# Hybrid block: bidirectional mLSTM heads, Fourier mixing, gated merge, residual norm

A Trainium2 kernel in Tile, and a series of changes to it. Each change is traced through the code, then its result is given.

The kernel streams weight units by DMA through three `raw` slots and splits each into high and low F32R parts, which three TensorE matmuls (`mm3`, or the same three written out) multiply and accumulate in PSUM. A 16-step loop projects the channels into `xm[i]`, runs `conv` for `xc[i]`, and collects the gate rows in `gate_ps` with `gate_mm`, using `w_gate` that `fold_gates` builds from the `grep` tiles. Four heads then use the gate rows to weight score blocks, after which a merge, a DFT stage and the output projection follow. SBUF tiles share single-slot tags such as `sa4` or `vblk`, and PSUM tiles share four `acc` and four `wk` banks. Tile orders all engines by data dependences and by these slots, which pass from tile to tile in the order of first writes in the code.

## The inputs

The reference program's inputs, by name, type and shape:

~~~text
x: float32 [1, 512, 1024]
norm_w: float32 [1, 1024]
w_in: float32 [1, 1024, 10240]
w_fourier: float32 [1, 1024, 1024]
conv_w: float32 [1, 5, 2048]
conv_b: float32 [1, 2048]
w_q: float32 [1, 512, 4, 4]
w_k: float32 [1, 512, 4, 4]
w_v: float32 [1, 512, 4, 4]
w_igate_fwd: float32 [1, 6144, 4]
b_igate_fwd: float32 [1, 4]
w_fgate_fwd: float32 [1, 6144, 4]
b_fgate_fwd: float32 [1, 4]
w_igate_bwd: float32 [1, 6144, 4]
b_igate_bwd: float32 [1, 4]
w_fgate_bwd: float32 [1, 6144, 4]
b_fgate_bwd: float32 [1, 4]
hnorm_w: float32 [1, 2048]
skip_w: float32 [1, 2048]
w_mlstm: float32 [1, 2048, 1024]
w_out: float32 [1, 1024, 1024]
final_norm_w: float32 [1024]
~~~

## The kernel

This version passes the check below.

~~~python
from contextlib import ExitStack
import concourse.bass as bass
import concourse.tile as tile
from concourse import mybir
from concourse._compat import with_exitstack
F32 = mybir.dt.float32
F32R = mybir.dt.float32r
AF = mybir.ActivationFunctionType
ALU = mybir.AluOpType
AX = mybir.AxisListType
S = 512
D = 1024
P = 128
NH = 4
EPS = 1e-6
NRAW = 3
NWARM = 10
FROM_PSUM = 8
Z_FIRST = 2
Z_EARLY = 3
Z_FILL = 1
O_POOL = (0, 1, 2, 3)
Z_POOL = (0, 1)
CONV0 = 3
CLAG = 5
GP0 = 3
FOLD_AT = 3
XML0 = 2
GLAG = 4
def XML_ENG(gp, ve, i):
    return gp if i >= XML0 else ve
UNORM = 4
V_NW, V_CB, V_CW, V_HN, V_SK = 0, 8, 24, 104, 120
V_WQ, V_WV, V_WK, V_WKR, V_END = 136, 200, 264, 328, 584
C_ID, C_MASK, C_BSEL, C_SEL, C_END = 0, 128, 160, 168, 296
F_CC, F_ST, F_ROW, F_END = 0, 514, 1026, 1155
@with_exitstack
def hybrid_block(ctx: ExitStack, tc, xT, xn, units, vecs, gates, gbias, consts, dft, fnw, out):
    nc = tc.nc
    te, ve, se, gp = nc.tensor, nc.vector, nc.scalar, nc.gpsimd
    top = ctx.enter_context(tc.tile_pool(name="top", bufs=1))
    ps = ctx.enter_context(tc.tile_pool(name="ps", bufs=4, space=bass.MemoryType.PSUM))
    count = [0]
    def tl(tag, shape, dtype=F32, bufs=1):
        count[0] += 1
        return top.tile(shape, dtype, tag=tag, name=f"{tag}_{count[0]}", bufs=bufs)
    def bank(tag, cols=512, rows=P):
        count[0] += 1
        return ps.tile([rows, cols], F32, tag=tag, name=f"{tag}_{count[0]}", bufs=4)
    def t2k(dtype=F32, cols=S):
        return tl("t2k", [P, cols], dtype, bufs=3)
    def hi_of(dst, src, scale=1.0):
        se.activation(dst, src, AF.Copy, scale=scale)
    def lo_of(eng, dst, src, hi):
        eng.tensor_tensor(out=dst, in0=src, in1=hi.bitcast(F32), op=ALU.subtract)
    def mm3(acc, wh, wl, xh, xl, start, stop):
        te.matmul(acc, wh, xh, start=start, stop=False)
        te.matmul(acc, wh, xl, start=False, stop=False)
        te.matmul(acc, wl, xh, start=False, stop=stop)
    nunits = units.shape[0]
    raws, split = {}, {}
    state = {"raw": 0, "split": 0, "next": 0}
    def fetch():
        i = state["raw"]
        if i < nunits:
            raws[i] = tl("raw", [P, 1024], bufs=NRAW)
            nc.sync.dma_start(raws[i], units[i])
            state["raw"] += 1
    def raw_unit(i):
        while state["raw"] <= i:
            fetch()
        return raws.pop(i)
    def prepare(eng=None):
        i = state["split"]
        if i < nunits - 8:
            r = raw_unit(i)
            hi = tl("whi", [P, 1024], F32R, bufs=2)
            lo = tl("wlo", [P, 1024], F32R, bufs=2)
            hi_of(hi, r)
            lo_of(eng or ve, lo, r, hi)
            split[i] = (hi, lo)
            state["split"] += 1
            fetch()
    def unit(eng=None, ahead=1):
        i = state["next"]
        while state["split"] < min(i + 1 + ahead, nunits - 8):
            prepare(eng)
        state["next"] += 1
        return split.pop(i)
    ones = tl("ones", [P, P])
    gp.memset(ones, 1.0)
    mhalf = tl("mhalf", [P, 1])
    gp.memset(mhalf, -0.5)
    warm = tl("warm", [P, 1])
    se.activation(warm, mhalf, AF.Silu)
    junk = bank("wk")
    for n in range(NWARM):
        te.matmul(junk[:, 0:P], ones, ones, start=True, stop=True)
    vc = tl("vecs", [P, V_WKR])
    def col(o):
        return vc[:, o : o + 1]
    xt2 = [tl(t, [P, 2, S]) for t in ("so0", "so1", "sz0", "sz1")]
    xt = [xt2[k // 2][:, k % 2, :] for k in range(8)]
    nc.sync.dma_start(vc[:, 0:8], vecs[:, 0:8])
    nc.sync.dma_start(xt[0], xT[0])
    raws[0] = tl("raw", [P, 1024], bufs=NRAW)
    state["raw"] = state["split"] = 1
    split[0] = (tl("whi", [P, 1024], F32R, bufs=2), tl("wlo", [P, 1024], F32R, bufs=2))
    for n in range(2):
        hs = slice(n * S, (n + 1) * S)
        nc.sync.dma_start(raws[0][:, hs], units[0][:, hs])
        hi_of(split[0][0][:, hs], raws[0][:, hs])
        lo_of(ve, split[0][1][:, hs], raws[0][:, hs], split[0][0][:, hs])
    for k in range(1, 8):
        nc.sync.dma_start(xt[k], xT[k])
    fetch()
    nc.sync.dma_start(vc[:, 8:V_WKR], vecs[:, 8:V_WKR])
    wkr = tl("a_col", [P, 16, 4, 4])
    nc.sync.dma_start(wkr, vecs[:, V_WKR:V_END].rearrange("p (i c d) -> p i c d", i=16, c=4))
    ident_c = tl("consts", [P, C_END])
    nc.sync.dma_start(ident_c, consts)
    ident = ident_c[:, C_ID : C_ID + P]
    mask = ident_c[:, C_MASK : C_MASK + 32]
    grep = {}
    for n, t in enumerate(("sa5", "sb5", "sa6", "sb6", "sa7", "sb7")):
        j, half = n // 2, n % 2
        grep[j, half] = tl(t, [P, 8, 16, 4])
        nc.sync.dma_start(grep[j, half], gates[:, j, 8 * half : 8 * half + 8].rearrange("p i (g d) -> p i g d", d=4))
    fetch()
    h_hi = [tl(f"hhi{k}", [P, 2, S], F32R) for k in range(4)]
    h_lo = [tl(f"hlo{k}", [P, 2, S], F32R) for k in range(4)]
    def hv(t, k):
        return t[k // 2][:, k % 2, :]
    def wview(name):
        return vc[:, name : name + 64].rearrange("p (i d) -> p i d", i=16)
    xw_hi = [tl(f"sa{8 + k}", [P, S], F32R) for k in range(8)]
    xw_lo = [tl(f"sb{8 + k}", [P, S], F32R) for k in range(8)]
    for k in range(8):
        hi_of(xw_hi[k], xt[k], scale=col(V_NW + k))
        ve.scalar_tensor_tensor(out=xw_lo[k], in0=xt[k], scalar=col(V_NW + k), in1=xw_hi[k].bitcast(F32),
                                op0=ALU.mult, op1=ALU.subtract)
    sqs = []
    for g in range(2):
        part = []
        for k in range(4):
            sq = tl(f"{('sa', 'sb')[g]}{k}", [P, S])
            if g == 0:
                gp.tensor_tensor(out=sq, in0=xt[k], in1=xt[k], op=ALU.mult)
            else:
                se.activation(sq, xt[4 + k], AF.Square)
            part.append(sq)
        for k in range(1, 4):
            (gp, ve)[g].tensor_tensor(out=part[0], in0=part[0], in1=part[k], op=ALU.add)
        sqs.append(part[0])
    w_gate = [tl(f"wf{j}", [P, 16, 32], F32R) for j in range(2)]
    m4 = tl("m4", [P, 16, 4])
    prod = tl("em_r", [P, 16, 4, 4])
    ve.tensor_tensor(out=prod, in0=wkr, in1=wview(V_WQ).unsqueeze(2).to_broadcast([P, 16, 4, 4]), op=ALU.mult)
    ve.tensor_reduce(out=m4, in_=prod, axis=AX.X, op=ALU.add)
    ve.tensor_scalar(out=m4, in0=m4, scalar1=float(512.0 ** -0.5), scalar2=None, op0=ALU.mult)
    def fold_gates():
        folds = [tl("sa4", [P, 2, 16, 16]), tl("sb4", [P, 1, 16, 16])]
        for j, off in enumerate((V_WQ, V_WK, V_WV)):
            dst = folds[j // 2][:, j % 2]
            for half in range(2):
                hs = slice(8 * half, 8 * half + 8)
                g = grep[j, half]
                gp.tensor_tensor(out=g, in0=g, in1=wview(off)[:, hs].unsqueeze(2).to_broadcast([P, 8, 16, 4]), op=ALU.mult)
                ve.tensor_reduce(out=dst[:, hs, :], in_=g, axis=AX.X, op=ALU.add)
        f = folds[0]
        ve.tensor_tensor(out=f[:, 0], in0=f[:, 0], in1=f[:, 1], op=ALU.add)
        for j in range(2):
            src = folds[j][:, 0]
            se.activation(w_gate[j][:, :, 0:16], src, AF.Copy)
            ve.tensor_tensor(out=w_gate[j][:, :, 16:32], in0=src, in1=w_gate[j][:, :, 0:16].bitcast(F32), op=ALU.subtract)
    gate_ps = bank("wk", rows=32)
    pending = []
    xm, xc = {}, {}
    def gate_mm(item, last):
        i, ops = item
        n = 0
        for j, (h, l) in enumerate(ops):
            for r in (h, l):
                te.matmul(gate_ps, w_gate[j][:, i, :], r, start=i == 0 and n == 0, stop=last and n == 3)
                n += 1
    rb = tl("vblk", [P, S])
    def norm_rows():
        ssq = bank("wk", cols=4)
        for b in range(4):
            for g in range(2):
                te.matmul(ssq[:, b : b + 1], sqs[g][:, b * P : (b + 1) * P], ones[:, 0:1], start=g == 0, stop=g == 1)
        rc = tl("rc", [P, 4])
        ve.tensor_scalar(out=rc, in0=ssq, scalar1=1.0 / D, scalar2=EPS, op0=ALU.mult, op1=ALU.add)
        gp.tensor_tensor(out=rc, in0=rc, in1=mhalf[:, 0:1].to_broadcast([P, 4]), op=ALU.pow)
        diag = tl("sa1", [P, 4, P])
        ve.tensor_tensor(out=diag, in0=ident.unsqueeze(1).to_broadcast([P, 4, P]),
                         in1=rc.unsqueeze(2).to_broadcast([P, 4, P]), op=ALU.mult)
        rbp = bank("wk")
        te.matmul(rbp, ones, diag.rearrange("p b c -> p (b c)"), start=True, stop=True)
        se.activation(rb, rbp, AF.Copy)
    def norm_h(ks):
        for k in ks:
            t = xt[k]
            gp.tensor_tensor(out=t, in0=t, in1=rb, op=ALU.mult)
            hi_of(hv(h_hi, k), t, scale=col(V_NW + k))
            ve.scalar_tensor_tensor(out=hv(h_lo, k), in0=t, scalar=col(V_NW + k), in1=hv(h_hi, k).bitcast(F32),
                                    op0=ALU.mult, op1=ALU.subtract)
    slots = ["phi", "plo", "vhi", "vlo"]
    def conv(i, src):
        cv = t2k()
        cw = [col(V_CW + 5 * i + k) for k in range(5)]
        se.activation(cv, src, AF.Identity, scale=cw[2], bias=col(V_CB + i))
        for k, o, s in ((0, slice(2, 512), slice(0, 510)), (1, slice(1, 512), slice(0, 511)),
                        (3, slice(0, 511), slice(1, 512)), (4, slice(0, 510), slice(2, 512))):
            ve.scalar_tensor_tensor(out=cv[:, o], in0=src[:, s], scalar=cw[k], in1=cv[:, o], op0=ALU.mult, op1=ALU.add)
        if i % 6 < 4:
            xmh, xml, xch, xcl = (tl(f"{slots[i % 6]}{n}", [P, S], F32R) for n in range(4))
        else:
            pr = [tl(f"{('so', 'sz')[i % 6 - 4]}{n}", [P, 2, S], F32R) for n in range(2)]
            xmh, xml, xch, xcl = pr[0][:, 0, :], pr[0][:, 1, :], pr[1][:, 0, :], pr[1][:, 1, :]
        hi_of(xmh, src)
        lo_of(XML_ENG(gp, ve, i), xml, xm[i], xmh)
        xc[i] = tl(f"sb{i}", [P, S])
        se.activation(xc[i], cv, AF.Silu)
        hi_of(xch, xc[i])
        lo_of(ve, xcl, xc[i], xch)
        pending.append((i, ((xch, xcl), (xmh, xml))))
    def proj(eng=None):
        wh, wl = unit(eng)
        acc = bank("acc")
        for k in range(8):
            ks = slice(k * P, (k + 1) * P)
            mm3(acc, wh[:, ks], wl[:, ks], hv(h_hi, k), hv(h_lo, k), k == 0, k == 7)
        return acc
    sz = []
    def z_unit(d):
        if not sz:
            z2 = [tl(f"sz{n}", [P, 2, S]) for n in range(2)]
            sz.extend(z2[n // 2][:, n % 2, :] for n in range(4))
        acc = proj(gp if d in Z_POOL else ve)
        se.activation(sz[d], acc, AF.Silu)
    late = []
    for i in range(16):
        wh, wl = unit(eng=gp if i >= GP0 else ve)
        acc = bank("acc")
        for k in range(8):
            ks = slice(k * P, (k + 1) * P)
            xh, xl = (xw_hi[k], xw_lo[k]) if i < UNORM else (hv(h_hi, k), hv(h_lo, k))
            mm3(acc, wh[:, ks], wl[:, ks], xh, xl, k == 0, k == 7)
        if i == 0:
            norm_rows()
        xm[i] = tl(f"sa{i}", [P, S])
        if i < UNORM:
            ve.tensor_tensor(out=xm[i], in0=acc, in1=rb, op=ALU.mult)
        else:
            se.activation(xm[i], acc, AF.Copy)
        if i in (1, 2):
            norm_h(range(4 * i - 4, 4 * i))
        if i == FOLD_AT:
            fold_gates()
        late.append((i, xm[i] if i < FROM_PSUM else acc))
        if i >= CONV0 and late:
            conv(*late.pop(0))
        while len(late) > CLAG:
            conv(*late.pop(0))
        if i >= FROM_PSUM - 1:
            while late:
                conv(*late.pop(0))
        while len(pending) > (GLAG if i < FROM_PSUM else 2):
            gate_mm(pending.pop(0), False)
    for d in range(Z_FIRST):
        z_unit(d)
    while pending:
        item = pending.pop(0)
        gate_mm(item, not pending)
    a_col = tl("a_col", [P, 4, 64])
    em_r = tl("em_r", [P, S], F32R)
    mx_r = tl("mx_r", [P, S], F32R)
    bsel = tl("bsel", [P, 8], F32R)
    def gate_chain():
        gb = tl("gb", [64, 2])
        nc.sync.dma_start(gb, gbias)
        graw = t2k()
        se.activation(graw[0:32, :], gate_ps, AF.Copy)
        spare = [tl(t, [64, 2, S]) for t in ("so0", "so1")]
        s0, s1, s2, s3 = spare[0][:, 0, :], spare[0][:, 1, :], spare[1][:, 0, :], spare[1][:, 1, :]
        s4, s5 = tl("wf2", [64, S]), tl("wf3", [64, S])
        ig, z, e, u, w = s0, s1, s2, s3, s4
        for j, t in enumerate((ig, z)):
            sp = bank("acc", rows=64)
            te.matmul(sp, ident_c[0:32, C_SEL + 64 * j : C_SEL + 64 * j + 64], graw[0:32, :], start=True, stop=True)
            se.activation(t[0:32, :], sp[0:32, :], AF.Identity, bias=gb[0:32, j : j + 1])
            se.activation(t[32:64, ::-1], sp[32:64, :], AF.Identity, bias=gb[32:64, j : j + 1])
        se.activation(e, z, AF.Abs)
        se.activation(e, e, AF.Exp, scale=-1.0)
        ve.tensor_scalar(out=u, in0=e, scalar1=1.0, scalar2=None, op0=ALU.add)
        ve.scalar_tensor_tensor(out=w, in0=u, scalar=-1.0, in1=e, op0=ALU.add, op1=ALU.subtract)
        se.activation(u, u, AF.Ln)
        ve.scalar_tensor_tensor(out=w, in0=z, scalar=0.0, in1=w, op0=ALU.min, op1=ALU.add)
        ve.tensor_tensor(out=w, in0=w, in1=u, op=ALU.subtract)
        fc = e
        ve.tensor_tensor_scan(out=fc, data0=ones[0:64, 0:1].to_broadcast([64, S]), data1=w, initial=0.0,
                              op0=ALU.mult, op1=ALU.add)
        a, mx = u, z
        ve.tensor_tensor(out=a, in0=ig, in1=fc, op=ALU.subtract)
        ve.tensor_tensor_scan(out=mx, data0=a, data1=a, initial=0.0, op0=ALU.max, op1=ALU.max)
        ve.tensor_tensor(out=fc, in0=fc, in1=mx, op=ALU.add)
        an, mxn, mn = s5, s0, s4
        for dst, srct in ((an, a), (mxn, mx), (mn, fc)):
            ve.tensor_copy(dst[0:32, :], srct[0:32, :])
            ve.tensor_copy(dst[32:64, ::-1], srct[32:64, :])
        for dst, srct in ((mx_r, mxn), (em_r, mn)):
            se.activation(dst[0:64, :], srct, AF.Copy)
            ve.tensor_tensor(out=dst[64:128, :], in0=srct, in1=dst[0:64, :].bitcast(F32), op=ALU.subtract)
        se.activation(bsel, ident_c[:, C_BSEL : C_BSEL + 8], AF.Copy)
        return an
    def gate_cols(an):
        tp = bank("acc", cols=256)
        for b in range(4):
            te.transpose(tp[:, b * 64 : (b + 1) * 64], an[:, b * P : (b + 1) * P], ident[0:64, 0:64])
        ve.tensor_copy(a_col.rearrange("p b r -> p (b r)"), tp)
    ones_r = tl("ones_r", [P, 1], F32R)
    se.activation(ones_r, ones[:, 0:1], AF.Copy)
    u_hi, u_lo = {}, {}
    rows = gate_chain()
    for h in range(NH):
        c0 = 4 * h
        mb = tl("t2k", [P, 4, 32, 4], bufs=3)
        vb = tl("vblk", [P, 4, 32, 4])
        mh = tl("mhi", [P, 4, P], F32R)
        ml = tl("mlo", [P, 4, P], F32R)
        mk = mask.unsqueeze(1).unsqueeze(3).to_broadcast([P, 4, 32, 4])
        gp.tensor_tensor(out=mb, in0=m4[:, c0 : c0 + 4, :].unsqueeze(2).to_broadcast([P, 4, 32, 4]), in1=mk, op=ALU.mult)
        gp.tensor_tensor(out=vb, in0=wview(V_WV)[:, c0 : c0 + 4, :].unsqueeze(2).to_broadcast([P, 4, 32, 4]), in1=mk, op=ALU.mult)
        mbf = mb.rearrange("p i n c -> p i (n c)")
        vbf = vb.rearrange("p i n c -> p i (n c)")
        hi_of(mh, mbf)
        lo_of(ve, ml, mbf, mh)
        xh, xl, qh, ql = [], [], [], []
        for d in range(4):
            a_, b_ = tl(f"phi{d}", [P, S], F32R), tl(f"plo{d}", [P, S], F32R)
            hi_of(a_, xc[c0 + d])
            lo_of(ve, b_, xc[c0 + d], a_)
            xh.append(a_)
            xl.append(b_)
        for d in range(4):
            acc = bank("wk")
            mm3(acc, mh[:, d, :], ml[:, d, :], xh[d], xl[d], True, True)
            a_, b_ = tl(f"vhi{d}", [P, S], F32R), tl(f"vlo{d}", [P, S], F32R)
            hi_of(a_, acc)
            lo_of(ve, b_, acc, a_)
            qh.append(a_)
            ql.append(b_)
        def decay():
            ws = [tl(f"wf{b}", [P, 640]) for b in range(4)]
            for dr in range(2):
                bc = bank("acc")
                te.matmul(bc, bsel[:, 4 * dr + h : 4 * dr + h + 1].to_broadcast([P, P]), mx_r, start=True, stop=True)
                for b in range(4):
                    n = (b + 1) * P
                    o, s = (slice(n, 640), slice(b * P, S)) if dr == 0 else (slice(0, n), slice(0, n))
                    r = 32 * dr + h
                    se.activation(ws[b][:, o], bc[:, s], AF.Exp, scale=-1.0, bias=a_col[:, b, r : r + 1])
            for b in range(4):
                n = (b + 1) * P
                blk = ws[b][:, n : n + P]
                gp.affine_select(out=blk, in_=blk, compare_op=ALU.is_ge, fill=0.0, base=0,
                                 pattern=[[1, P]], channel_multiplier=-1)
                blk = ws[b][:, n - P : n]
                gp.affine_select(out=blk, in_=blk, compare_op=ALU.is_ge, fill=0.0, base=0,
                                 pattern=[[-1, P]], channel_multiplier=1)
            return ws
        if h > 0:
            ws = decay()
        sps = []
        for b in range(4):
            sp = bank("wk")
            bs = slice(b * P, (b + 1) * P)
            for d in range(4):
                mm3(sp, xh[d][:, bs], xl[d][:, bs], qh[d], ql[d], d == 0, d == 3)
            sps.append(sp)
        if h > 0:
            sz.clear()
        else:
            for d in range(Z_FIRST, Z_EARLY):
                z_unit(d)
            gate_cols(rows)
            ws = decay()
        ops = [bank("acc") for _ in range(4)]
        def o_unit(n):
            wh, wl = unit(eng=gp if n in O_POOL else ve)
            for k2 in range(2):
                k = 2 * n + k2
                for t in range(4):
                    ts = slice(t * P, (t + 1) * P)
                    ks = slice(k2 * S, (k2 + 1) * S)
                    te.matmul(ops[t], hv(h_hi, k)[:, ts], wh[:, ks], start=k == 0, stop=False)
                    te.matmul(ops[t], hv(h_hi, k)[:, ts], wl[:, ks], start=False, stop=False)
                    te.matmul(ops[t], hv(h_lo, k)[:, ts], wh[:, ks], start=False, stop=k == 7)
        o_unit(0)
        so2 = [tl(f"so{n}", [P, 2, S]) for n in range(2)]
        so = [so2[t // 2][:, t % 2, :] for t in range(4)]
        def o_gate():
            for t in range(4):
                se.activation(so[t], ops[t], AF.Sigmoid)
        for b in range(4):
            n = (b + 1) * P
            ve.tensor_tensor(out=ws[b][:, 0:n], in0=sps[b][:, 0:n], in1=ws[b][:, 0:n], op=ALU.mult)
            ve.tensor_tensor(out=ws[b][:, n:640], in0=sps[b][:, n - P : S], in1=ws[b][:, n:640], op=ALU.mult)
        sf, sb_ = t2k(), t2k()
        for eng, acc, first, rest, off in ((ve, sf, 0, (1, 2, 3), P), (gp, sb_, 3, (2, 1, 0), 0)):
            for b in rest:
                n = (b + 1) * P
                rng = slice(n - P, S) if off else slice(0, n)
                wr = slice(n, 640) if off else slice(0, n)
                if b == rest[0]:
                    full = slice(P, 640) if off else slice(0, S)
                    keep = slice(0, P) if off else slice(n, S)
                    keepw = slice(P, 2 * P) if off else slice(n, S)
                    eng.tensor_copy(acc[:, keep], ws[first][:, keepw])
                    fr = slice(2 * P, 640) if off else slice(0, n)
                    eng.tensor_tensor(out=acc[:, rng], in0=ws[first][:, fr], in1=ws[b][:, wr], op=ALU.add)
                else:
                    eng.tensor_tensor(out=acc[:, rng], in0=acc[:, rng], in1=ws[b][:, wr], op=ALU.add)
        o_unit(1)
        rs = []
        for dr, acc in enumerate((sf, sb_)):
            em = tl(("mhi", "mlo")[dr], [P, S])
            bc = bank("wk")
            te.matmul(bc, bsel[:, 4 * dr + h : 4 * dr + h + 1].to_broadcast([P, P]), em_r, start=True, stop=True)
            se.activation(em, bc, AF.Exp, scale=-1.0)
            sh, sl = tl(f"vhi{3 - dr}", [P, S], F32R), tl(f"vlo{3 - dr}", [P, S], F32R)
            hi_of(sh, acc)
            lo_of(ve, sl, acc, sh)
            den = bank("wk")
            for part, rr in enumerate((sh, sl)):
                te.matmul(den, ones_r[:, 0:1].to_broadcast([P, P]), rr, start=part == 0, stop=part == 1)
            r = t2k()
            se.activation(r, den, AF.Abs)
            ve.tensor_tensor(out=r, in0=r, in1=em, op=ALU.max)
            ve.reciprocal(out=r, in_=r)
            rs.append(r)
        o_unit(2)
        whi, wlo = [], []
        for b in range(4):
            n = (b + 1) * P
            ve.tensor_tensor(out=ws[b][:, n:640], in0=rs[0][:, n - P : S], in1=ws[b][:, n:640], op=ALU.mult)
            ve.tensor_tensor(out=ws[b][:, 0:n], in0=rs[1][:, 0:n], in1=ws[b][:, 0:n], op=ALU.mult)
            ve.tensor_tensor(out=ws[b][:, n - P : n], in0=ws[b][:, n - P : n], in1=ws[b][:, n : n + P], op=ALU.add)
            a_, b_ = tl(f"phi{b}", [P, 640], F32R), tl(f"plo{b}", [P, 640], F32R)
            hi_of(a_, ws[b])
            lo_of(ve, b_, ws[b], a_)
            whi.append(a_)
            wlo.append(b_)
        vh, vl = [], []
        for b in range(4):
            vp = bank("wk")
            for d in range(4):
                ds = slice(d * P, (d + 1) * P)
                te.matmul(vp[:, ds], xm[c0 + d][:, b * P : (b + 1) * P], vbf[:, d, :], start=True, stop=True)
            a_, b_ = tl(f"vhi{b}", [P, S], F32R), tl(f"vlo{b}", [P, S], F32R)
            hi_of(a_, vp)
            lo_of(ve, b_, vp, a_)
            vh.append(a_)
            vl.append(b_)
        o_unit(3)
        o_gate()
        for d in range(Z_FILL if h > 0 else 0):
            z_unit(d)
        ss = tl("ss", [P, 4], bufs=2)
        for t in range(4):
            pv = bank("wk")
            for b in range(4):
                o = (t if t <= b else t + 1) * P
                mm3(pv, whi[b][:, o : o + P], wlo[b][:, o : o + P], vh[b], vl[b], b == 0, b == 3)
            ve.tensor_tensor(out=so[t], in0=pv, in1=so[t], op=ALU.mult)
            sq = t2k()
            se.activation(sq, so[t], AF.Square, accum_out=ss[:, t : t + 1])
            r = tl("rr", [P, 1], bufs=4)
            gp.tensor_scalar(out=r, in0=ss[:, t : t + 1], scalar1=1.0 / 512, scalar2=EPS, op0=ALU.mult, op1=ALU.add)
            gp.tensor_tensor(out=r, in0=r, in1=mhalf, op=ALU.pow)
            ve.tensor_scalar(out=so[t], in0=so[t], scalar1=r, scalar2=None, op0=ALU.mult)
        for d in range(4):
            if d >= (Z_FILL if h > 0 else Z_EARLY):
                z_unit(d)
            c = c0 + d
            gp.tensor_scalar(out=xc[c], in0=xc[c], scalar1=col(V_SK + c), scalar2=0.0, op0=ALU.mult, op1=ALU.add)
        for d in range(4):
            c = c0 + d
            tp = bank("wk")
            for t in range(4):
                te.transpose(tp[:, t * P : (t + 1) * P], so[t][:, d * P : (d + 1) * P], ident)
            uu = t2k()
            ve.scalar_tensor_tensor(out=uu, in0=tp, scalar=col(V_HN + c), in1=xc[c], op0=ALU.mult, op1=ALU.add)
            ve.tensor_tensor(out=uu, in0=uu, in1=sz[d], op=ALU.mult)
            u_hi[c] = tl(f"sa{c}", [P, S], F32R)
            u_lo[c] = tl(f"sb{c}", [P, S], F32R)
            hi_of(u_hi[c], uu)
            lo_of(ve, u_lo[c], uu, u_hi[c])
    mg = []
    for j in range(8):
        acc = proj()
        t = tl(f"{('vhi', 'vlo')[j // 4]}{j % 4}", [P, S])
        se.activation(t, acc, AF.Sigmoid)
        mg.append(t)
    for j in range(8):
        acc = bank("acc")
        for half in range(2):
            wh, wl = unit()
            for k in range(8):
                c = 8 * half + k
                ks = slice(k * P, (k + 1) * P)
                mm3(acc, wh[:, ks], wl[:, ks], u_hi[c], u_lo[c], c == 0, c == 15)
        ve.tensor_tensor(out=mg[j], in0=acc, in1=mg[j], op=ALU.mult)
    d_ch = tl("wf0", [P, 2, 257])
    d_pos = tl("wf1", [P, 512])
    d_row = tl("wf2", [1, 129])
    nc.sync.dma_start(d_ch, dft[:, F_CC:F_ST].rearrange("p (c k) -> p c k", c=2))
    nc.sync.dma_start(d_pos, dft[:, F_ST:F_ROW])
    nc.sync.dma_start(d_row, dft[0:1, F_ROW:F_END])
    mid = tl("plo2", [P, 2, P])
    mid_l = tl("plo3", [1, P])
    gp.memset(mid, 0.0)
    gp.memset(mid_l, 0.0)
    def stage1(g, xf):
        lv = tl(f"so{g % 2}", [P, 2, 2, 256])
        xe, xo = lv[:, 0], lv[:, 1]
        fe = tl(f"phi{g % 2}", [P, 2, 257])
        fo = tl(f"plo{g % 2}", [P, 2, 256])
        fwd, rev = xf[:, :, 1:256], xf[:, :, 511:256:-1]
        ve.tensor_tensor(out=xe[:, :, 1:256], in0=fwd, in1=rev, op=ALU.add)
        ve.tensor_tensor(out=xo[:, :, 1:256], in0=fwd, in1=rev, op=ALU.subtract)
        x0, xmid = xf[:, :, 0:1], xf[:, :, 256:257]
        gp.tensor_tensor(out=fe[:, :, 0:1], in0=x0, in1=xmid, op=ALU.add)
        gp.tensor_tensor(out=fe[:, :, 129:130], in0=x0, in1=xmid, op=ALU.subtract)
        gp.memset(fo[:, :, 0:1], 0.0)
        ve.tensor_tensor(out=fe[:, :, 1:128], in0=xe[:, :, 1:128], in1=xe[:, :, 255:128:-1], op=ALU.add)
        ve.tensor_tensor(out=fe[:, :, 130:257], in0=xe[:, :, 1:128], in1=xe[:, :, 255:128:-1], op=ALU.subtract)
        ve.tensor_tensor(out=fo[:, :, 1:128], in0=xo[:, :, 1:128], in1=xo[:, :, 255:128:-1], op=ALU.subtract)
        ve.tensor_tensor(out=fo[:, :, 128:255], in0=xo[:, :, 1:128], in1=xo[:, :, 255:128:-1], op=ALU.add)
        ve.tensor_copy(fe[:, :, 128:129], xe[:, :, 128:129])
        ve.tensor_copy(fo[:, :, 255:256], xo[:, :, 128:129])
        uv = tl(f"phi{2 + g % 2}", [P, 514])
        ul = tl("ul", [1, 129], bufs=2)
        p1 = bank("wk")
        for n, o in enumerate((0, 129)):
            for c in range(2):
                te.matmul(p1[:, 129 * n : 129 * n + 129], fe[:, c, o : o + P], d_ch[:, c, 0:129], start=c == 0, stop=c == 1)
        se.activation(uv[:, 0:258], p1[:, 0:258], AF.Copy)
        p2 = bank("wk")
        for n in range(2):
            for c in range(2):
                te.matmul(p2[:, P * n : P * n + P], fo[:, c, P * n : P * n + P], d_ch[:, c, 129:257], start=c == 0, stop=c == 1)
        for c in range(2):
            te.matmul(p2[0:1, 256:385], fe[:, c, 128:129], d_ch[:, c, 0:129], start=c == 0, stop=c == 1)
        se.activation(uv[:, 258:514], p2[:, 0:256], AF.Copy)
        ve.tensor_copy(ul, p2[0:1, 256:385])
        for n in range(2):
            gp.tensor_copy(mid[:, n, 32 * g : 32 * g + 1], uv[:, 129 * n + 128 : 129 * n + 129])
        gp.tensor_copy(mid_l[:, 32 * g : 32 * g + 1], ul[:, 128:129])
        return uv, ul
    ys = {}
    ev, od = d_pos[:, 0:129], d_pos[:, 129:257]
    def stage2(g, uv, ul):
        ab = bank("wk")
        te.matmul(ab[:, 0:257:2], uv[:, 0:128], ev, start=True, stop=False)
        te.matmul(ab[:, 0:257:2], ul[:, 0:128], d_row, start=False, stop=True)
        te.matmul(ab[:, 1:256:2], uv[:, 129:257], od, start=True, stop=True)
        te.matmul(ab[:, 258:511:2], uv[:, 258:386], d_pos[:, 257:384], start=True, stop=True)
        te.matmul(ab[:, 257:512:2], uv[:, 386:514], d_pos[:, 384:512], start=True, stop=True)
        bsb = tl(("mhi", "mlo")[g % 2], [P, 255])
        se.activation(bsb, ab[:, 257:512], AF.Copy)
        for n, (o1, o2) in enumerate(((ALU.subtract, ALU.add), (ALU.add, ALU.subtract))):
            y = tl(f"sa{2 * g + n}", [P, S])
            ve.tensor_tensor(out=y[:, 1:256], in0=ab[:, 1:256], in1=bsb, op=o1)
            ve.tensor_tensor(out=y[:, 511:256:-1], in0=ab[:, 1:256], in1=bsb, op=o2)
            ve.tensor_copy(y[:, 0:257:256], ab[:, 0:257:256])
            ys[2 * g + n] = y
    def middle():
        cr = bank("wk")
        te.matmul(cr[:, 0:257:2], mid[:, 0, :], ev, start=True, stop=False)
        te.matmul(cr[:, 0:257:2], mid_l, d_row, start=False, stop=True)
        te.matmul(cr[:, 1:256:2], mid[:, 1, :], od, start=True, stop=True)
        for g in range(4):
            row = cr[32 * g : 32 * g + 1, :]
            y = ys[2 * g + 1]
            se.activation(y[0:1, 0:257], row[:, 0:257], AF.Copy)
            se.activation(y[0:1, 511:256:-1], row[:, 1:256], AF.Copy)
    xfs, uvs = {}, {}
    for g in range(4):
        xf = tl(f"sz{g % 2}", [P, 2, S])
        for n in range(2):
            acc = proj()
            se.activation(xf[:, n, :], acc, AF.Copy)
        xfs[g] = xf
        if g > 0:
            uvs[g - 1] = stage1(g - 1, xfs.pop(g - 1))
        if g > 1:
            stage2(g - 2, *uvs.pop(g - 2))
    f_hi, f_lo = {}, {}
    for n, j in enumerate((0, 2, 4, 6, 1, 3, 5, 7)):
        acc = proj()
        s_ = t2k()
        se.activation(s_, acc, AF.Silu)
        if n == 0:
            uvs[3] = stage1(3, xfs.pop(3))
        if n == 1:
            stage2(2, *uvs.pop(2))
        if n == 2:
            stage2(3, *uvs.pop(3))
            middle()
        y = ys.pop(j)
        ve.tensor_tensor(out=y, in0=y, in1=s_, op=ALU.mult)
        f_hi[j] = tl(f"sa{8 + j}", [P, S], F32R)
        f_lo[j] = tl(f"sb{8 + j}", [P, S], F32R)
        hi_of(f_hi[j], y)
        lo_of(ve, f_lo[j], y, f_hi[j])
    m_hi, m_lo = [], []
    fn = tl("sz0", [P, D])
    nc.sync.dma_start(fn, fnw)
    for j in range(8):
        acc = proj()
        ga = t2k()
        se.activation(ga, acc, AF.Sigmoid)
        wh, wl = unit()
        acc = bank("acc")
        for k in range(8):
            ks = slice(k * P, (k + 1) * P)
            mm3(acc, wh[:, ks], wl[:, ks], f_hi[k], f_lo[k], k == 0, k == 7)
        ve.tensor_tensor(out=ga, in0=acc, in1=ga, op=ALU.mult)
        ve.tensor_tensor(out=ga, in0=ga, in1=mg[j], op=ALU.add)
        mh_ = tl(f"sa{j}", [P, S], F32R)
        ml_ = tl(f"sb{j}", [P, S], F32R)
        hi_of(mh_, ga)
        lo_of(ve, ml_, ga, mh_)
        m_hi.append(mh_)
        m_lo.append(ml_)
    wo = {}
    for n in range(8):
        r = raw_unit(nunits - 8 + n)
        if n == 0 or n >= 4:
            th, tlo = ("so0", "so1") if n == 0 else (f"hhi{n - 4}", f"hlo{n - 4}")
            hi, lo = tl(th, [P, 2, S], F32R), tl(tlo, [P, 2, S], F32R)
            rv = r.rearrange("p (k c) -> p k c", k=2)
            hi_of(hi, rv)
            lo_of(ve, lo, rv, hi)
            for k2 in range(2):
                wo[2 * n + k2] = (hi[:, k2, :], lo[:, k2, :])
        else:
            for k2 in range(2):
                if n < 3:
                    t = ("phi", "plo")[n - 1]
                    hi, lo = tl(f"{t}{2 * k2}", [P, S], F32R), tl(f"{t}{2 * k2 + 1}", [P, S], F32R)
                else:
                    hi, lo = tl(f"wf{2 * k2}", [P, S], F32R), tl(f"wf{2 * k2 + 1}", [P, S], F32R)
                rv = r[:, k2 * S : (k2 + 1) * S]
                hi_of(hi, rv)
                lo_of(ve, lo, rv, hi)
                wo[2 * n + k2] = (hi, lo)
        fetch()
    res = {}
    for t in range(4):
        for half in range(2):
            res[t, half] = tl(f"{('sa', 'sb')[half]}{8 + t}", [P, S])
            nc.sync.dma_start(res[t, half], xn[t * P : (t + 1) * P, half * S : (half + 1) * S])
    for t in range(4):
        ss = tl("fss", [P, 2], bufs=2)
        ts = slice(t * P, (t + 1) * P)
        zs = []
        for half in range(2):
            acc = bank("acc")
            hs = slice(half * S, (half + 1) * S)
            for k in range(8):
                wh, wl = wo[8 * half + k]
                te.matmul(acc, m_hi[k][:, ts], wh, start=k == 0, stop=False)
                te.matmul(acc, m_hi[k][:, ts], wl, start=False, stop=False)
                te.matmul(acc, m_lo[k][:, ts], wh, start=False, stop=k == 7)
            y = res[t, half]
            ve.tensor_tensor(out=y, in0=acc, in1=y, op=ALU.add)
            sq = t2k()
            se.activation(sq, y, AF.Square, accum_out=ss[:, half : half + 1])
            ve.tensor_tensor(out=y, in0=y, in1=fn[:, hs], op=ALU.mult)
            zs.append(y)
        r = tl("rr", [P, 1], bufs=4)
        gp.tensor_tensor(out=r, in0=ss[:, 0:1], in1=ss[:, 1:2], op=ALU.add)
        gp.tensor_scalar(out=r, in0=r, scalar1=1.0 / D, scalar2=EPS, op0=ALU.mult, op1=ALU.add)
        gp.tensor_tensor(out=r, in0=r, in1=mhalf, op=ALU.pow)
        se.activation(zs[0], zs[0], AF.Copy, scale=r)
        ve.tensor_scalar(out=zs[1], in0=zs[1], scalar1=r, scalar2=None, op0=ALU.mult)
        for half in range(2):
            nc.sync.dma_start(out[ts, half * S : (half + 1) * S], zs[half])
def _layouts(inputs):
    import numpy as np
    w_in = np.asarray(inputs["w_in"])[0]
    def cols(c0, n=128, perm=None):
        idx = np.arange(c0, c0 + n) if perm is None else perm
        return w_in[:, idx].reshape(8, 128, n).transpose(1, 0, 2).reshape(128, 8 * n)
    def moving(w, c0):
        return [w[2 * i * 128 : (2 * i + 2) * 128, c0 : c0 + 512].reshape(2, 128, 512).transpose(1, 0, 2).reshape(128, 1024)
                for i in range(4)]
    fperm = []
    for g in range(4):
        fperm.append(256 * g + np.arange(128))
        fperm.append(256 * g + np.concatenate([[128], np.arange(255, 128, -1)]))
    us = [cols(2048 + 128 * i) for i in range(16)]
    for h in range(4):
        z = [cols(4096 + 512 * h + 128 * d) for d in range(4)]
        early = Z_EARLY if h == 0 else 0
        us += z[:early] + moving(w_in, 6144 + 512 * h) + z[early:]
    us += [cols(9216 + 128 * j) for j in range(8)]
    wm = np.asarray(inputs["w_mlstm"])[0]
    for j in range(8):
        for half in range(2):
            us.append(wm[1024 * half : 1024 * half + 1024, 128 * j : 128 * j + 128]
                      .reshape(8, 128, 128).transpose(1, 0, 2).reshape(128, 1024))
    us += [cols(128 * j) for j in range(8)]
    us += [cols(0, perm=1024 + fperm[j]) for j in (0, 2, 4, 6, 1, 3, 5, 7)]
    wf = np.asarray(inputs["w_fourier"])[0][np.concatenate(fperm)]
    for j in range(8):
        us.append(cols(8192 + 128 * j))
        us.append(wf[:, 128 * j : 128 * j + 128].reshape(8, 128, 128).transpose(1, 0, 2).reshape(128, 1024))
    wo = np.asarray(inputs["w_out"])[0]
    us += moving(wo, 0) + moving(wo, 512)
    units = np.stack(us)
    x = np.asarray(inputs["x"])[0]
    xT = x.T.reshape(8, 128, 512)
    def per_ch(v):
        return np.asarray(v).reshape(-1, 128).T
    def blk(w):
        return np.asarray(w)[0].reshape(16, 128, 4).transpose(1, 0, 2).reshape(128, 64)
    cw = np.asarray(inputs["conv_w"])[0].T.reshape(16, 128, 5).transpose(1, 0, 2).reshape(128, 80)
    wkr = np.repeat(np.asarray(inputs["w_k"])[0].reshape(512, 16), 4, axis=0).reshape(16, 128, 16).transpose(1, 0, 2).reshape(128, 256)
    vecs = np.concatenate([per_ch(inputs["norm_w"][0]), per_ch(inputs["conv_b"][0]), cw, per_ch(inputs["hnorm_w"][0]),
                           per_ch(inputs["skip_w"][0]), blk(inputs["w_q"]), blk(inputs["w_v"]), blk(inputs["w_k"]), wkr], axis=1)
    gw = np.concatenate([np.asarray(inputs[n])[0] for n in ("w_igate_fwd", "w_igate_bwd", "w_fgate_fwd", "w_fgate_bwd")], axis=1)
    gates = np.stack([np.repeat(gw[2048 * j : 2048 * j + 2048].reshape(512, 4, 16).transpose(0, 2, 1).reshape(512, 64), 4, axis=0).reshape(16, 128, 64).transpose(1, 0, 2)
                      for j in range(3)], axis=1)
    gbias = np.zeros((64, 2), np.float32)
    for j, n in enumerate("if"):
        gbias[0:4, j] = np.asarray(inputs[f"b_{n}gate_fwd"])[0]
        gbias[32:36, j] = np.asarray(inputs[f"b_{n}gate_bwd"])[0]
    consts = np.zeros((128, C_END), np.float32)
    consts[:, C_ID : C_ID + 128] = np.eye(128)
    consts[np.arange(128), C_MASK + np.arange(128) // 4] = 1.0
    for dr in range(2):
        for h in range(4):
            consts[32 * dr + h, C_BSEL + 4 * dr + h] = 1.0
            consts[64 + 32 * dr + h, C_BSEL + 4 * dr + h] = 1.0
            for j in range(2):
                for part in range(2):
                    consts[16 * part + 8 * j + 4 * dr + h, C_SEL + 64 * j + 32 * dr + h] = 1.0
    sc = 1.0 / np.sqrt(512.0 * 256.0)
    c = np.arange(256)[:, None]
    k = np.arange(129)[None, :]
    cc = np.concatenate([np.cos(2 * np.pi * (c * k % 256) / 256), np.sin(2 * np.pi * (c * k[:, :128] % 256) / 256)], axis=1)
    p0 = np.arange(128)[:, None]
    pos = [np.cos(2 * np.pi * (p0 * np.arange(0, 257, 2) % 512) / 512), np.cos(2 * np.pi * (p0 * np.arange(1, 256, 2) % 512) / 512),
           np.sin(2 * np.pi * (p0 * np.arange(2, 255, 2) % 512) / 512),
           np.sin(2 * np.pi * ((p0 + 1) * np.arange(1, 256, 2) % 512) / 512)]
    row = np.zeros((128, 129))
    row[0] = np.where(np.arange(129) % 2 == 0, 1.0, -1.0)
    dft = np.concatenate([cc.reshape(2, 128, 257).transpose(1, 0, 2).reshape(128, 514)] + [sc * m for m in pos] + [sc * row],
                         axis=1).astype(np.float32)
    fnw = np.broadcast_to(np.asarray(inputs["final_norm_w"])[None, :], (128, 1024))
    return [("xT", xT), ("xn", x), ("units", units), ("vecs", vecs), ("gates", gates), ("gbias", gbias),
            ("consts", consts), ("dft", dft), ("fnw", fnw)]
def kernel(**inputs):
    import numpy as np
    import concourse.bacc as bacc
    from concourse.bass_utils import run_bass_kernel_spmd
    nc = bacc.Bacc("TRN2", target_bir_lowering=False, num_devices=1)
    arrays, args = {}, []
    for name, a in _layouts(inputs):
        a = np.ascontiguousarray(a)
        arrays[f"in_{name}_dram"] = a
        args.append(nc.dram_tensor(f"in_{name}_dram", a.shape, mybir.dt.from_np(a.dtype), kind="ExternalInput").ap())
    args.append(nc.dram_tensor("out_0_dram", (S, D), F32, kind="ExternalOutput").ap())
    with tile.TileContext(nc, schedule_with_timeline_sim=True) as tc:
        hybrid_block(tc, *args)
    r = run_bass_kernel_spmd(nc, [arrays], core_ids=[0])
    return r.results[0]["out_0_dram"].reshape(1, S, D)
~~~

## The check

Each version is built for the chip and then run in the instruction-level simulator with its race detector on. The run must end, and the outputs must be finite and agree with the reference within bounds. A version can fail by a data race (a PSUM bank conflict among them), a semaphore race, a deadlock, NaN or inf, wrong values, a read of memory that it has not written, or a refusal by the build. The simulator fills memory that was never written with NaN and refuses most reads of bytes that still belong to an earlier tile. Tile gives a tile its slot at its first write; tiles of one tag take their slots in the order in which the code first writes them, while other ready work may be reordered; a deadlock over slots is found when the kernel is built.

## Change 1, to the kernel above

~~~diff
--- before.py
+++ after.py
@@ -16,20 +16,30 @@
 NRAW = 3
 NWARM = 10
 FROM_PSUM = 8
+SQ_ACT = 8
 Z_FIRST = 2
 Z_EARLY = 3
 Z_FILL = 1
-O_POOL = (0, 1, 2, 3)
-Z_POOL = (0, 1)
+O_POOL = ()
+Z_POOL = ()
 CONV0 = 3
 CLAG = 5
-GP0 = 3
-FOLD_AT = 3
-XML0 = 2
+GP0 = 99
+FOLD_AT = 6
+LOAD_AT = 3
+Z_AT = (4,8)
+MAN = 1
+MANB = 0
+XML0 = 99
 GLAG = 4
 def XML_ENG(gp, ve, i):
     return gp if i >= XML0 else ve
+def SQ_ADD(gp, ve):
+    return (gp if SQ_POOL else ve, ve)
 UNORM = 4
+SQ_POOL = 0
+FOLD_DVE = 1
+HN_DVE = range(8)
 V_NW, V_CB, V_CW, V_HN, V_SK = 0, 8, 24, 104, 120
 V_WQ, V_WV, V_WK, V_WKR, V_END = 136, 200, 264, 328, 584
 C_ID, C_MASK, C_BSEL, C_SEL, C_END = 0, 128, 160, 168, 296
@@ -121,11 +131,6 @@
     nc.sync.dma_start(ident_c, consts)
     ident = ident_c[:, C_ID : C_ID + P]
     mask = ident_c[:, C_MASK : C_MASK + 32]
-    grep = {}
-    for n, t in enumerate(("sa5", "sb5", "sa6", "sb6", "sa7", "sb7")):
-        j, half = n // 2, n % 2
-        grep[j, half] = tl(t, [P, 8, 16, 4])
-        nc.sync.dma_start(grep[j, half], gates[:, j, 8 * half : 8 * half + 8].rearrange("p i (g d) -> p i g d", d=4))
     fetch()
     h_hi = [tl(f"hhi{k}", [P, 2, S], F32R) for k in range(4)]
     h_lo = [tl(f"hlo{k}", [P, 2, S], F32R) for k in range(4)]
@@ -144,13 +149,13 @@
         part = []
         for k in range(4):
             sq = tl(f"{('sa', 'sb')[g]}{k}", [P, S])
-            if g == 0:
+            if 4 * g + k >= 8 - SQ_ACT:
+                se.activation(sq, xt[4 * g + k], AF.Square)
+            else:
                 gp.tensor_tensor(out=sq, in0=xt[k], in1=xt[k], op=ALU.mult)
-            else:
-                se.activation(sq, xt[4 + k], AF.Square)
             part.append(sq)
         for k in range(1, 4):
-            (gp, ve)[g].tensor_tensor(out=part[0], in0=part[0], in1=part[k], op=ALU.add)
+            (SQ_ADD(gp, ve)[g]).tensor_tensor(out=part[0], in0=part[0], in1=part[k], op=ALU.add)
         sqs.append(part[0])
     w_gate = [tl(f"wf{j}", [P, 16, 32], F32R) for j in range(2)]
     m4 = tl("m4", [P, 16, 4])
@@ -158,6 +163,12 @@
     ve.tensor_tensor(out=prod, in0=wkr, in1=wview(V_WQ).unsqueeze(2).to_broadcast([P, 16, 4, 4]), op=ALU.mult)
     ve.tensor_reduce(out=m4, in_=prod, axis=AX.X, op=ALU.add)
     ve.tensor_scalar(out=m4, in0=m4, scalar1=float(512.0 ** -0.5), scalar2=None, op0=ALU.mult)
+    grep = {}
+    def load_gates():
+        for n, t in enumerate(("sa5", "sb5", "sa6", "sb6", "sa7", "sb7")):
+            j, half = n // 2, n % 2
+            grep[j, half] = tl(t, [P, 8, 16, 4])
+            nc.sync.dma_start(grep[j, half], gates[:, j, 8 * half : 8 * half + 8].rearrange("p i (g d) -> p i g d", d=4))
     def fold_gates():
         folds = [tl("sa4", [P, 2, 16, 16]), tl("sb4", [P, 1, 16, 16])]
         for j, off in enumerate((V_WQ, V_WK, V_WV)):
@@ -165,7 +176,7 @@
             for half in range(2):
                 hs = slice(8 * half, 8 * half + 8)
                 g = grep[j, half]
-                gp.tensor_tensor(out=g, in0=g, in1=wview(off)[:, hs].unsqueeze(2).to_broadcast([P, 8, 16, 4]), op=ALU.mult)
+                (ve if FOLD_DVE else gp).tensor_tensor(out=g, in0=g, in1=wview(off)[:, hs].unsqueeze(2).to_broadcast([P, 8, 16, 4]), op=ALU.mult)
                 ve.tensor_reduce(out=dst[:, hs, :], in_=g, axis=AX.X, op=ALU.add)
         f = folds[0]
         ve.tensor_tensor(out=f[:, 0], in0=f[:, 0], in1=f[:, 1], op=ALU.add)
@@ -201,7 +212,7 @@
     def norm_h(ks):
         for k in ks:
             t = xt[k]
-            gp.tensor_tensor(out=t, in0=t, in1=rb, op=ALU.mult)
+            (ve if k in HN_DVE else gp).tensor_tensor(out=t, in0=t, in1=rb, op=ALU.mult)
             hi_of(hv(h_hi, k), t, scale=col(V_NW + k))
             ve.scalar_tensor_tensor(out=hv(h_lo, k), in0=t, scalar=col(V_NW + k), in1=hv(h_hi, k).bitcast(F32),
                                     op0=ALU.mult, op1=ALU.subtract)
@@ -219,7 +230,7 @@
             pr = [tl(f"{('so', 'sz')[i % 6 - 4]}{n}", [P, 2, S], F32R) for n in range(2)]
             xmh, xml, xch, xcl = pr[0][:, 0, :], pr[0][:, 1, :], pr[1][:, 0, :], pr[1][:, 1, :]
         hi_of(xmh, src)
-        lo_of(XML_ENG(gp, ve, i), xml, xm[i], xmh)
+        lo_of(XML_ENG(gp, ve, i), xml, src, xmh)
         xc[i] = tl(f"sb{i}", [P, S])
         se.activation(xc[i], cv, AF.Silu)
         hi_of(xch, xc[i])
@@ -240,7 +251,15 @@
         acc = proj(gp if d in Z_POOL else ve)
         se.activation(sz[d], acc, AF.Silu)
     late = []
+    zi = [0]
+    man = None
     for i in range(16):
+        if i in Z_AT:
+            z_unit(zi[0])
+            zi[0] += 1
+        if MAN and i == MANB:
+            man = tc.manual_schedule(engines={ve.engine})
+            man.__enter__()
         wh, wl = unit(eng=gp if i >= GP0 else ve)
         acc = bank("acc")
         for k in range(8):
@@ -256,6 +275,8 @@
             se.activation(xm[i], acc, AF.Copy)
         if i in (1, 2):
             norm_h(range(4 * i - 4, 4 * i))
+        if i == LOAD_AT:
+            load_gates()
         if i == FOLD_AT:
             fold_gates()
         late.append((i, xm[i] if i < FROM_PSUM else acc))
@@ -268,11 +289,13 @@
                 conv(*late.pop(0))
         while len(pending) > (GLAG if i < FROM_PSUM else 2):
             gate_mm(pending.pop(0), False)
-    for d in range(Z_FIRST):
+    for d in range(len(Z_AT), Z_FIRST):
         z_unit(d)
     while pending:
         item = pending.pop(0)
         gate_mm(item, not pending)
+    if man:
+        man.__exit__(None, None, None)
     a_col = tl("a_col", [P, 4, 64])
     em_r = tl("em_r", [P, S], F32R)
     mx_r = tl("mx_r", [P, S], F32R)
@@ -702,10 +725,19 @@
     for g in range(4):
         fperm.append(256 * g + np.arange(128))
         fperm.append(256 * g + np.concatenate([[128], np.arange(255, 128, -1)]))
-    us = [cols(2048 + 128 * i) for i in range(16)]
+    us = []
+    zc = 0
+    for i in range(16):
+        if i in Z_AT:
+            us.append(cols(4096 + 128 * zc))
+            zc += 1
+        us.append(cols(2048 + 128 * i))
     for h in range(4):
         z = [cols(4096 + 512 * h + 128 * d) for d in range(4)]
         early = Z_EARLY if h == 0 else 0
+        if h == 0:
+            us += z[zc:early] + moving(w_in, 6144) + z[early:]
+            continue
         us += z[:early] + moving(w_in, 6144 + 512 * h) + z[early:]
     us += [cols(9216 + 128 * j) for j in range(8)]
     wm = np.asarray(inputs["w_mlstm"])[0]
~~~

The change moves Pool work to other engines, loads gates at step 3 and folds them at 6, runs two `z_unit` calls inside the loop, and schedules VectorE manually. Two things are to be checked: whether the `sz` tiles and the `pr` tiles of `conv` can take `sz0` and `sz1` in code order, and whether `grep` is read before `xm[5]` and `xm[6]` need its slots.

`z_unit(0)` at step 4 first writes `sz[0]`, half of the tile on `sz0`, and head 0's `in1=sz[d]` multiplies keep that one slot. `conv(5)`, at step 7, puts `pr[0]` on `sz0`, and `gate_mm` must read it before head 0 has its gates. That is a circle of its own. On `sz1` the order is safe, since `z2[1]` is first written by `z_unit(2)`, inside head 0. But `conv(5)` reads `xm[5]`, so `pr[0]` asks for `sz0` only once `xm[5]` exists.

`load_gates` puts `grep[0, 0]` on `sa5` at step 3, before `xm[5]` at step 5; `sa6` is likewise held by `grep[1, 0]`. The last reader is the `fold_gates` reduce at step 6, which first writes `folds[0]` on `sa4`. `xm[4]` holds `sa4` until head 1's `vp` matmuls.

Those need `vblk`, held by head 0's `vb` until head 0's `vp`, whose `wk` banks follow four `sps` tiles. The `sps` tiles keep all four `wk` slots until they are multiplied by `ws`, `ws` waits for `gate_ps`, and `gate_ps` for `w_gate[0]`, made from `folds[0]`. This circle stops `xm[5]`, so it is met before the one on `sz0`.

Verdict: it deadlocks.

Result: the version deadlocked.

~~~text
DeadlockException: Deadlock detected!
Tile vblk_383_1784 (needed by I-1788, InstTensorTensor from kernel.py::357) is waiting for a slot of tag 'vblk' of pool 'top' (bufs=1); all of that tag's slots are held by vblk_259_1207.
Tile sa5_112_498 (needed by I-499, InstActivation from kernel.py::275) is waiting for a slot of tag 'sa5' of pool 'top' (bufs=1); all of that tag's slots are held by sa5_79_356.
Tile sa6_123_547 (needed by I-548, InstActivation from kernel.py::275) is waiting for a slot of tag 'sa6' of pool 'top' (bufs=1); all of that tag's slots are held by sa6_81_360.
Tile raw_159_697 (needed by I-698, InstDMACopy from kernel.py::77) is waiting for a slot of tag 'raw' of pool 'top' (bufs=3); all of that tag's slots are held by raw_110_471, raw_121_520, raw_134_588.
[cut]
~~~

## Change 2, to the kernel above

~~~diff
--- before.py
+++ after.py
@@ -101,20 +101,9 @@
         return vc[:, o : o + 1]
     xt2 = [tl(t, [P, 2, S]) for t in ("so0", "so1", "sz0", "sz1")]
     xt = [xt2[k // 2][:, k % 2, :] for k in range(8)]
-    nc.sync.dma_start(vc[:, 0:8], vecs[:, 0:8])
-    nc.sync.dma_start(xt[0], xT[0])
-    raws[0] = tl("raw", [P, 1024], bufs=NRAW)
-    state["raw"] = state["split"] = 1
-    split[0] = (tl("whi", [P, 1024], F32R, bufs=2), tl("wlo", [P, 1024], F32R, bufs=2))
-    for n in range(2):
-        hs = slice(n * S, (n + 1) * S)
-        nc.sync.dma_start(raws[0][:, hs], units[0][:, hs])
-        hi_of(split[0][0][:, hs], raws[0][:, hs])
-        lo_of(ve, split[0][1][:, hs], raws[0][:, hs], split[0][0][:, hs])
-    for k in range(1, 8):
+    for k in range(8):
         nc.sync.dma_start(xt[k], xT[k])
-    fetch()
-    nc.sync.dma_start(vc[:, 8:V_WKR], vecs[:, 8:V_WKR])
+    prepare()
     wkr = tl("a_col", [P, 16, 4, 4])
     nc.sync.dma_start(wkr, vecs[:, V_WKR:V_END].rearrange("p (i c d) -> p i c d", i=16, c=4))
     ident_c = tl("consts", [P, C_END])
@@ -141,20 +130,16 @@
                                 op0=ALU.mult, op1=ALU.subtract)
     sqs = []
     for g in range(2):
-        part = []
-        for k in range(4):
-            sq = tl(f"{('sa', 'sb')[g]}{k}", [P, S])
-            if g == 0:
-                gp.tensor_tensor(out=sq, in0=xt[k], in1=xt[k], op=ALU.mult)
-            else:
-                se.activation(sq, xt[4 + k], AF.Square)
-            part.append(sq)
+        acc = tl(f"sa{2 + g}", [P, S])
+        se.activation(acc, xt[4 * g], AF.Square)
         for k in range(1, 4):
-            (gp, ve)[g].tensor_tensor(out=part[0], in0=part[0], in1=part[k], op=ALU.add)
-        sqs.append(part[0])
+            sq = tl(f"sb{2 + g}", [P, S])
+            se.activation(sq, xt[4 * g + k], AF.Square)
+            gp.tensor_tensor(out=acc, in0=acc, in1=sq, op=ALU.add)
+        sqs.append(acc)
     w_gate = [tl(f"wf{j}", [P, 16, 32], F32R) for j in range(2)]
     m4 = tl("m4", [P, 16, 4])
-    prod = tl("em_r", [P, 16, 4, 4])
+    prod = tl("em_col", [P, 16, 4, 4])
     ve.tensor_tensor(out=prod, in0=wkr, in1=wview(V_WQ).unsqueeze(2).to_broadcast([P, 16, 4, 4]), op=ALU.mult)
     ve.tensor_reduce(out=m4, in_=prod, axis=AX.X, op=ALU.add)
     ve.tensor_scalar(out=m4, in0=m4, scalar1=float(512.0 ** -0.5), scalar2=None, op0=ALU.mult)
~~~

The change replaces the hand-split opening loads with a loop over `xT` and `prepare()`, accumulates squares in `sa2` and `sa3`, and gives `prod` the tag `em_col`. Two things are to be checked: whether the SBUF budget holds the `em_col` slot beside all other tags, and whether every column of `vc` that `col` and `wview` read is written first.

In the version it starts from, `prod` borrows tag `em_r`, which a later `[P, S]` tile needs anyway. Per partition the large tags come to 203 KiB: 64 for `sa`/`sb`, 32 for `hhi`/`hlo`, 36 for `phi` to `vlo`, 28 for `raw`, `whi` and `wlo`, 16 for `so`/`sz`, 10 for `wf`, 6 for `t2k`, and 11 for `vblk`, `em_r`, `mx_r`, `mhi`, `mlo` and `a_col`. `ones`, `vecs`, `consts`, `m4`, two `ul` slots and the tiny tiles add 4428 bytes, giving about 207.3 KiB without padding. `em_col` holds 256 floats, 1 KiB more, while no tag disappears. The total passes 208.3 KiB, and the Trainium skill, page "SBUF — State Buffer", leaves about 208 KiB of the 224. The pool does not fit.

Both DMAs into `vc`, columns 0 to 8 and 8 to `V_WKR`, are deleted, and no other line writes `vc`. `col(V_NW + k)` and `wview(V_WQ)` would read unwritten memory. The pool is placed while the kernel is built, so its size alone makes the build refuse.

Verdict: the build refuses it.

Result: the version was refused by the build.

~~~text
ValueError: Not enough space for pool "top" with 208.6875 kb per partition, max_allocated=0 in MemoryType.SB. There was 207.8740234375 kb per partition left
  Pool allocated at kernel.py:41
  line 764, in kernel: hybrid_block(tc, *args)
~~~

## Change 3, to the kernel above

~~~diff
--- before.py
+++ after.py
@@ -16,20 +16,30 @@
 NRAW = 3
 NWARM = 10
 FROM_PSUM = 8
+SQ_ACT = 8
 Z_FIRST = 2
 Z_EARLY = 3
 Z_FILL = 1
-O_POOL = (0, 1, 2, 3)
-Z_POOL = (0, 1)
+O_POOL = ()
+Z_POOL = ()
 CONV0 = 3
 CLAG = 5
-GP0 = 3
-FOLD_AT = 3
-XML0 = 2
+GP0 = 99
+FOLD_AT = 6
+LOAD_AT = 3
+Z_AT = ()
+MAN = 0
+MANB = 0
+XML0 = 99
 GLAG = 4
 def XML_ENG(gp, ve, i):
     return gp if i >= XML0 else ve
+def SQ_ADD(gp, ve):
+    return (gp if SQ_POOL else ve, ve)
 UNORM = 4
+SQ_POOL = 0
+FOLD_DVE = 1
+HN_DVE = range(8)
 V_NW, V_CB, V_CW, V_HN, V_SK = 0, 8, 24, 104, 120
 V_WQ, V_WV, V_WK, V_WKR, V_END = 136, 200, 264, 328, 584
 C_ID, C_MASK, C_BSEL, C_SEL, C_END = 0, 128, 160, 168, 296
@@ -121,11 +131,6 @@
     nc.sync.dma_start(ident_c, consts)
     ident = ident_c[:, C_ID : C_ID + P]
     mask = ident_c[:, C_MASK : C_MASK + 32]
-    grep = {}
-    for n, t in enumerate(("sa5", "sb5", "sa6", "sb6", "sa7", "sb7")):
-        j, half = n // 2, n % 2
-        grep[j, half] = tl(t, [P, 8, 16, 4])
-        nc.sync.dma_start(grep[j, half], gates[:, j, 8 * half : 8 * half + 8].rearrange("p i (g d) -> p i g d", d=4))
     fetch()
     h_hi = [tl(f"hhi{k}", [P, 2, S], F32R) for k in range(4)]
     h_lo = [tl(f"hlo{k}", [P, 2, S], F32R) for k in range(4)]
@@ -144,13 +149,13 @@
         part = []
         for k in range(4):
             sq = tl(f"{('sa', 'sb')[g]}{k}", [P, S])
-            if g == 0:
+            if 4 * g + k >= 8 - SQ_ACT:
+                se.activation(sq, xt[4 * g + k], AF.Square)
+            else:
                 gp.tensor_tensor(out=sq, in0=xt[k], in1=xt[k], op=ALU.mult)
-            else:
-                se.activation(sq, xt[4 + k], AF.Square)
             part.append(sq)
         for k in range(1, 4):
-            (gp, ve)[g].tensor_tensor(out=part[0], in0=part[0], in1=part[k], op=ALU.add)
+            (SQ_ADD(gp, ve)[g]).tensor_tensor(out=part[0], in0=part[0], in1=part[k], op=ALU.add)
         sqs.append(part[0])
     w_gate = [tl(f"wf{j}", [P, 16, 32], F32R) for j in range(2)]
     m4 = tl("m4", [P, 16, 4])
@@ -158,6 +163,12 @@
     ve.tensor_tensor(out=prod, in0=wkr, in1=wview(V_WQ).unsqueeze(2).to_broadcast([P, 16, 4, 4]), op=ALU.mult)
     ve.tensor_reduce(out=m4, in_=prod, axis=AX.X, op=ALU.add)
     ve.tensor_scalar(out=m4, in0=m4, scalar1=float(512.0 ** -0.5), scalar2=None, op0=ALU.mult)
+    grep = {}
+    def load_gates():
+        for n, t in enumerate(("sa5", "sb5", "sa6", "sb6", "sa7", "sb7")):
+            j, half = n // 2, n % 2
+            grep[j, half] = tl(t, [P, 8, 16, 4])
+            nc.sync.dma_start(grep[j, half], gates[:, j, 8 * half : 8 * half + 8].rearrange("p i (g d) -> p i g d", d=4))
     def fold_gates():
         folds = [tl("sa4", [P, 2, 16, 16]), tl("sb4", [P, 1, 16, 16])]
         for j, off in enumerate((V_WQ, V_WK, V_WV)):
@@ -165,7 +176,7 @@
             for half in range(2):
                 hs = slice(8 * half, 8 * half + 8)
                 g = grep[j, half]
-                gp.tensor_tensor(out=g, in0=g, in1=wview(off)[:, hs].unsqueeze(2).to_broadcast([P, 8, 16, 4]), op=ALU.mult)
+                (ve if FOLD_DVE else gp).tensor_tensor(out=g, in0=g, in1=wview(off)[:, hs].unsqueeze(2).to_broadcast([P, 8, 16, 4]), op=ALU.mult)
                 ve.tensor_reduce(out=dst[:, hs, :], in_=g, axis=AX.X, op=ALU.add)
         f = folds[0]
         ve.tensor_tensor(out=f[:, 0], in0=f[:, 0], in1=f[:, 1], op=ALU.add)
@@ -201,7 +212,7 @@
     def norm_h(ks):
         for k in ks:
             t = xt[k]
-            gp.tensor_tensor(out=t, in0=t, in1=rb, op=ALU.mult)
+            (ve if k in HN_DVE else gp).tensor_tensor(out=t, in0=t, in1=rb, op=ALU.mult)
             hi_of(hv(h_hi, k), t, scale=col(V_NW + k))
             ve.scalar_tensor_tensor(out=hv(h_lo, k), in0=t, scalar=col(V_NW + k), in1=hv(h_hi, k).bitcast(F32),
                                     op0=ALU.mult, op1=ALU.subtract)
@@ -219,7 +230,7 @@
             pr = [tl(f"{('so', 'sz')[i % 6 - 4]}{n}", [P, 2, S], F32R) for n in range(2)]
             xmh, xml, xch, xcl = pr[0][:, 0, :], pr[0][:, 1, :], pr[1][:, 0, :], pr[1][:, 1, :]
         hi_of(xmh, src)
-        lo_of(XML_ENG(gp, ve, i), xml, xm[i], xmh)
+        lo_of(XML_ENG(gp, ve, i), xml, src, xmh)
         xc[i] = tl(f"sb{i}", [P, S])
         se.activation(xc[i], cv, AF.Silu)
         hi_of(xch, xc[i])
@@ -240,7 +251,15 @@
         acc = proj(gp if d in Z_POOL else ve)
         se.activation(sz[d], acc, AF.Silu)
     late = []
+    zi = [0]
+    man = None
     for i in range(16):
+        if i in Z_AT:
+            z_unit(zi[0])
+            zi[0] += 1
+        if MAN and i == MANB:
+            man = tc.manual_schedule(engines={ve.engine})
+            man.__enter__()
         wh, wl = unit(eng=gp if i >= GP0 else ve)
         acc = bank("acc")
         for k in range(8):
@@ -256,6 +275,8 @@
             se.activation(xm[i], acc, AF.Copy)
         if i in (1, 2):
             norm_h(range(4 * i - 4, 4 * i))
+        if i == LOAD_AT:
+            load_gates()
         if i == FOLD_AT:
             fold_gates()
         late.append((i, xm[i] if i < FROM_PSUM else acc))
@@ -268,11 +289,13 @@
                 conv(*late.pop(0))
         while len(pending) > (GLAG if i < FROM_PSUM else 2):
             gate_mm(pending.pop(0), False)
-    for d in range(Z_FIRST):
+    for d in range(len(Z_AT), Z_FIRST):
         z_unit(d)
     while pending:
         item = pending.pop(0)
         gate_mm(item, not pending)
+    if man:
+        man.__exit__(None, None, None)
     a_col = tl("a_col", [P, 4, 64])
     em_r = tl("em_r", [P, S], F32R)
     mx_r = tl("mx_r", [P, S], F32R)
@@ -702,10 +725,19 @@
     for g in range(4):
         fperm.append(256 * g + np.arange(128))
         fperm.append(256 * g + np.concatenate([[128], np.arange(255, 128, -1)]))
-    us = [cols(2048 + 128 * i) for i in range(16)]
+    us = []
+    zc = 0
+    for i in range(16):
+        if i in Z_AT:
+            us.append(cols(4096 + 128 * zc))
+            zc += 1
+        us.append(cols(2048 + 128 * i))
     for h in range(4):
         z = [cols(4096 + 512 * h + 128 * d) for d in range(4)]
         early = Z_EARLY if h == 0 else 0
+        if h == 0:
+            us += z[zc:early] + moving(w_in, 6144) + z[early:]
+            continue
         us += z[:early] + moving(w_in, 6144 + 512 * h) + z[early:]
     us += [cols(9216 + 128 * j) for j in range(8)]
     wm = np.asarray(inputs["w_mlstm"])[0]
~~~

The change moves Pool work to VectorE and ScalarE, loads `grep` through `load_gates` at step 3, folds at step 6, and leaves `Z_AT` empty and `MAN` zero. Two things are to be checked: whether `folds[0]` can take `sa4` at step 6 given the readers of `xm[4]`, and whether the `grep` tiles are released before `xm[5]` and `xm[6]` are first written.

`xm[4]` is written at step 4 and takes the only slot of `sa4`. With pops from step 3, `conv(4)` comes at step 7, and head 1's `vp` matmuls read `xm[c0 + d]` with `c0` 4 and `d` 0 later still. `folds[0]`, on the same tag, is first written by the `ve.tensor_reduce` of step 6, so it must wait for head 1.

Head 1 cannot get there. Its `vb` needs the one `vblk` slot, kept by head 0's `vb` until head 0's `vp` matmuls. Their `wk` banks follow head 0's four `sps` tiles, which occupy all four slots until multiplied by `ws`. `decay` builds `ws` from `mx_r`, which comes from `gate_ps`, whose matmuls with `j` 0 read `w_gate[0]`, made from `folds[0]`. The circle closes on `sa4`.

`load_gates` writes `grep` at step 3, so `grep[0, 0]` has `sa5` before `xm[5]` at step 5, and `grep[1, 0]` has `sa6` before `xm[6]`. Only the reduces of `fold_gates` end those tiles. The multiply on VectorE alters the engine, not the slot, so both `xm` tiles wait forever.

Verdict: it deadlocks.

Result: the version deadlocked.

~~~text
DeadlockException: Deadlock detected!
Tile vblk_383_1781 (needed by I-1785, InstTensorTensor from kernel.py::357) is waiting for a slot of tag 'vblk' of pool 'top' (bufs=1); all of that tag's slots are held by vblk_259_1204.
Tile sa5_106_462 (needed by I-463, InstActivation from kernel.py::275) is waiting for a slot of tag 'sa5' of pool 'top' (bufs=1); all of that tag's slots are held by sa5_79_354.
Tile sa4_118_513 (needed by I-516, InstTensorReduce from kernel.py::180) is waiting for a slot of tag 'sa4' of pool 'top' (bufs=1); all of that tag's slots are held by sa4_95_413.
Tile sa6_117_511 (needed by I-512, InstActivation from kernel.py::275) is waiting for a slot of tag 'sa6' of pool 'top' (bufs=1); all of that tag's slots are held by sa6_81_358.
[cut]
~~~
